# A change to a kernel

A Trainium2 kernel in raw Bass. Each change is traced through the code before it is run; then its result is given, and at the end why.

## The inputs

From the reference program:

~~~python
D_MODEL = 2048
BATCH = 1
SEQ = 256
DEPTH = 1
D_MIX = D_MODEL
SSD_WIDTH = D_MIX // 2
ATT_WIDTH = D_MIX - SSD_WIDTH
SSD_HEAD_DIM = 64
SSD_HEADS = SSD_WIDTH // SSD_HEAD_DIM
SSD_GROUPS = 2
SSD_STATE = 128
SSD_CHUNK = 128
CONV_WIDTH = 4
CONV_CH = SSD_WIDTH + 2 * SSD_GROUPS * SSD_STATE
ATT_HEAD_DIM = 64
ATT_HEADS = ATT_WIDTH // ATT_HEAD_DIM
ATT_KV_HEADS = 4
ATT_GROUP = ATT_HEADS // ATT_KV_HEADS
KV_WIDTH = ATT_KV_HEADS * ATT_HEAD_DIM
CMP_BLOCK = 32
CMP_STRIDE = 16
CMP_HIDDEN = 256
SEL_BLOCK = 64
N_SELECT = 16
WINDOW = 512
Q_BLOCK = 128
N_BRANCH = 3
ROPE_THETA = 500000.0
ROPE_DIM = ATT_HEAD_DIM // 4
D_FF = -((-8 * D_MODEL) // (3 * 256)) * 256
NORM_EPS = 1e-6
NEG_INF = -1e30
FORCE_SCORE = 1e4
IN_WIDTHS = (SSD_WIDTH, CONV_CH, SSD_HEADS, ATT_WIDTH, KV_WIDTH, KV_WIDTH, KV_WIDTH, KV_WIDTH, KV_WIDTH, KV_WIDTH, ATT_HEADS * N_BRANCH)
D_IN = sum(IN_WIDTHS)
D_MIX_2 = D_MODEL
D_FOX = D_MIX_2 // 2
D_HGRN = D_MIX_2 - D_FOX
FOX_HEADS = 8
def setup_inputs(seed=0):
    out = dict(first_inputs(seed))
    for name, value in second_inputs(seed + 1).items():
        if name != "x":
            out[name + "_2"] = value
    return out
def setup_inputs(seed=0):
    import zlib
    import numpy as np
    out = dict(_drawn_inputs(seed))
    spreads = {}
    factors = {'conv_b': 2.723,
     'cmp_pe_k': 8.0,
     'g_mix_pre_2': 2.698,
     'g_hgrn_out_2': 34.892,
     'g_mix_post_2': 32.732,
     'g_ffn_pre_2': 41.439,
     'conv_b_2': 40.329,
     'g_ffn_post_2': 187.303,
     'g_ple_in_2': 189.705,
     'g_ple_post_2': 200.0}
    for name, (base, spread) in spreads.items():
        noise = np.random.default_rng([zlib.crc32(name.encode()), seed]).standard_normal(out[name].shape)
        drawn = base * np.exp(spread * noise) if base else spread * noise
        out[name] = jnp.asarray(drawn.astype(out[name].dtype))
    for name, factor in factors.items():
        out[name] = (out[name] * factor).astype(out[name].dtype)
    return out
~~~

## The kernel

This version passes the check below. Parts that the changes do not touch are left out, as marked.

~~~python
from contextlib import ExitStack
import numpy as np
import concourse.bass as bass
from concourse import mybir
F32 = mybir.dt.float32
F32R = mybir.dt.float32r
U8 = mybir.dt.uint8
ALU = mybir.AluOpType
ACT = mybir.ActivationFunctionType
AX = mybir.AxisListType
ds = bass.ds
P = 128
TOK = 256
NT = TOK // P
D = 2048
# ... lines 16 to 43 left out
O2_HF, O2_HI, O2_HG = (O2_HQ + i * W2 for i in range(1, 4))
# ... lines 45 to 49 left out
NFF = FF // CW
# ... lines 51 to 124 left out
def two_blocks(nc, a, upto=99):
    G, WIDTH = plan()
    NSTEP = len(WIDTH)
    ctx = ExitStack()
    with ctx:
# ... lines 130 to 139 left out
        H = at("H", [P, NT, D], F32, o_h)
# ... lines 141 to 148 left out
        C = at("C", [P, C_N], F32, o_c)
# ... lines 150 to 160 left out
        SM = at("SM", [P, 16], F32, o_c)
# ... lines 162 to 166 left out
        GP = at("GP", [P, D], F32, o_c)
        o_gp = (o_c + 511) // 512 * 512
        o_b = o_gp + D * 4
        XN = at("XN", [P, NT, D], F32, o_b)
# ... lines 171 to 234 left out
        NM, SUM = AT[:, 96:160], AT[:, 160:224]
# ... lines 236 to 243 left out
        Z2 = at("Z2", [P, NT, D_IN2], F32, o_b)
# ... lines 245 to 248 left out
        LG = [Z2[:, :, O2_V:O2_V + W2], Z2[:, :, O2_HG:O2_HG + W2]]
# ... lines 250 to 261 left out
        SF_ = at("SF_", [P, 128], F32, o_y + 36864)
        HN = at("HN", [P, 64], F32, o_y + 37376)
        CUM = at("CUM", [P, NT, W2], F32, o_gp)
# ... lines 265 to 270 left out
        pt = ctx.enter_context(nc.psum_tensor("pt", [P, 4, CW], F32))
# ... lines 272 to 280 left out
        bc_landed, p_landed, cmpw_landed, gain_landed = sem("bc_landed"), sem("p_landed"), sem("cmpw_landed"), sem("gain_landed")
        out_landed = sem("out_landed")
        consts_set, vec_turned, vec_ready = sem("consts_set"), sem("vec_turned"), sem("vec_ready")
        ss1, root, rstd_ready = sem("ss1"), sem("root"), sem("rstd_ready")
# ... lines 285 to 287 left out
        h_ready, h_block, h_first = sem("h_ready"), sem("h_block"), sem("h_first")
# ... lines 289 to 320 left out
        hc_sum, hc_out, hq_turned, hq_out, hk_turned, hk_out = (
            sem("hc_sum"), sem("hc_out"), sem("hq_turned"), sem("hq_out"), sem("hk_turned"), sem("hk_out"))
# ... lines 323 to 329 left out
        tri64 = C[:, C_TRI64:C_TRI64 + P]
# ... lines 331 to 343 left out
        def chunks_read(eng, n):
            for t in range(NT):
                eng.wait_ge(chunk_out[t], n)
# ... lines 347 to 507 left out
        def _(act):
# ... lines 509 to 516 left out
            def split(n, d=0, w=None):
# ... lines 518 to 523 left out
                A(whi[:, n % RING, 0:w], raw[:, n % RING, 0:w], ACT.Copy).then_inc(hi_ready, 1)
# ... lines 525 to 544 left out
            def evac_copy(dst, g, scale=1.0):
                def f(c, dc, used):
# ... lines 547 to 553 left out
                    A(dst[:, 0, ds(dc * CW + g["chunks"][c][1], w)], pg[:, b, 0:w], ACT.Copy, scale=scale).then_inc(chunk_out[0], 1)
                return f
            def evac_in1(c):
# ... lines 557 to 561 left out
                A(in1_home(c)[:, 0], in1_bank(c, 0)[:, 0:w], ACT.Copy, scale=SM[:, 4:5]).then_inc(chunk_out[0], 1)
            def evac_squares(g, n0):
                def f(c, dc, used):
# ... lines 565 to 567 left out
                    for t in range(NT):
# ... lines 569 to 572 left out
                        A(JQ[:, t, :], pg[:, b + t, :], ACT.Square, accum_out=PS[:, t, c:c + 1]).then_inc(sq_ready, 1)
# ... lines 574 to 576 left out
            def take_root(i, n):
                act.wait_ge(ss1, i + 1)
                A(SM[:, 2:4], SM[:, 0:2], ACT.Sqrt, scale=1.0 / n, bias=EPSC[:, 0:1]).then_inc(root, 1)
            def norm(i, src, n, junk, dst):
                squares(i, src, junk)
                take_root(i, n)
                if dst is not None:
                    act.wait_ge(rstd_ready, i + 1)
                    A(dst, src, ACT.Copy, scale=SM[:, 4:5]).then_inc(xn0, 1)
# ... lines 586 to 612 left out
            def x_back(i):
# ... lines 614 to 617 left out
                A(XT[:, :, (1 - i) * CW:(2 - i) * CW], pt[:, 0:2, :], ACT.Copy).then_inc(xt_out, 1)
# ... lines 619 to 644 left out
            def states():
                act.wait_ge(st_sum, 1)
                A(STA[:], pt[:, 2:4, :], ACT.Copy).then_inc(st_ready, 1)
# ... lines 648 to 651 left out
            def hid_out():
                act.wait_ge(hid_turned, 1)
                hid_k, hid_v = (pt[:, b, 0:P].rearrange("p (m c) -> p m c", c=64) for b in (1, 0))
                A(HK[:], hid_k[:, :, 0:60], ACT.Copy).then_inc(hid_act, 1)
# ... lines 656 to 667 left out
            def q_copy(n):
# ... lines 669 to 674 left out
                A(dst, src, ACT.Copy).then_inc(q_out, 1)
            def k_copy(b):
                act.wait_ge(k_turned, b + 1)
                A(KTT[:, b], pt[:, 2:4, :].rearrange("p b (c n) -> p (b c) n", n=TOK), ACT.Copy).then_inc(k_out, 1)
# ... lines 679 to 685 left out
            def pc_copy(n):
                act.wait_ge(pc_turned, n + 1)
                if n == 0:
                    act.wait_ge(consts_set, 3)
                    A(PCT[:, 0].rearrange("p t k n -> p (t k n)"), pt[:, 2, :], ACT.Copy).then_inc(pct_ready, 1)
                else:
                    A(PCT[:, 1, n - 1].rearrange("p k n -> p (k n)"), misc[:, 0:TOK], ACT.Copy).then_inc(pct_ready, 1)
            def s_soft(u):
                nk = P * (1 + UNITS[u][1])
                act.wait_ge(s_max, u + 1)
                for j in range(4):
                    x = S[:, u % 3, j // 2, j % 2, 0:nk]
                    ins = A(x, x, ACT.Exp, bias=NM[:, 4 * u + j:4 * u + j + 1], scale=HD ** -0.5,
                            accum_out=SUM[:, 4 * u + j:4 * u + j + 1])
                ins.then_inc(s_exp, 1)
            def p_copy(v, kb):
# ... lines 702 to 704 left out
                A(PT[:, v % 2, kb], bank4(2), ACT.Copy).then_inc(p_out, 1)
            def o_high(v):
                b, t, kv = UNITS[v]
                act.wait_ge(o_sum, v + 1)
                A(OHA[:, 2 * kv:2 * kv + 2, t * P:(t + 1) * P], pt[:, 3, 0:TOK].rearrange("p (x n) -> p x n", x=2), ACT.Copy).then_inc(o_hi, 1)
            def side(n):
                if n in (2, 4):
                    prep(0, lambda k: V_ATTN + k, AH, 1 + n // 2)
                if n == 3:
                    for c in range(4):
                        act.wait_ge(x_landed[c], 16)
                    squares(0, H[:, 0, :], XN[:, 0, :])
                if n == 5:
                    take_root(0, D)
# ... lines 719 to 786 left out
                if n == 100:
                    act.wait_ge(ys_ready, 2)
                    norm(1, YS[:, 0, :], SSD_W, JUNK[:, 0, :], YS[:, 0, :])
# ... lines 790 to 795 left out
            def ffn(g, hooks, between):
                N, S_ = g["N"], g["S"]
                def pair(c, d, between={}):
                    for h in range(4):
                        hooks[h](c, d)
                        for j in range(4):
                            between.get(4 * h + j, no)()
                            split(N + c * 16 + 4 * (h + 1) + j, d * 16, CW)
                pair(0, 0, between)
                with act.Fori(0, NFF - 1) as i:
                    pair(1, i)
            def down(g, hooks, evac, between={}):
                N, S_, n = g["N"], g["S"], len(g["chunks"])
                for c in range(n):
                    for j in range(S_):
                        if c == 0 and j % 4 == 0 and j // 4 < len(hooks):
                            hooks[j // 4]()
                        between.get((c, j), no)()
# ... lines 814 to 816 left out
            def f1_hi(c, d):
                act.wait_ge(f_turned, c + d)
                A(FH[:, ds((d + c - 1) * 4, 4), :], pt[:, 0:2, :].rearrange("p b (c n) -> p (b c) n", n=TOK), ACT.Copy)\
                    .then_inc(f_hi, 1)
            def f1_silu(c, d):
                b = 2 * (F1["C"] % 2)
                act.wait_ge(step_used, F1["N"] + 16 * c + 8 + d * 16)
                if c:
                    chunks_read(act, F1["C"] + 2 * c + d * 2)
                else:
                    act.wait_ge(rstd_ready, 3)
                for t in range(NT):
                    A(SG[:, t, :], pg[:, b + t, :], ACT.Silu, scale=SM[:, 4 + t:5 + t]).then_inc(chunk_out[t], 1)
            def f2_up(c, d):
                act.wait_ge(step_used, F2["N"] + 16 * c + d * 16)
                act.wait_ge(c_sum, 2 * c - 1 + d * 2)
                A(UT[:], pt[:, :, TOK:2 * TOK], ACT.Copy).then_inc(chunk_out[0], 1)
# ... lines 834 to 843 left out
            def f2_gate(c, d):
                act.wait_ge(step_used, F2["N"] + 16 * c + 8 + d * 16)
                if c:
                    act.wait_ge(c_sum, 2 * c + d * 2)
                    A(UT[:], pg[:, :, TOK:2 * TOK], ACT.Copy).then_inc(chunk_out[0], 1)
                else:
                    b = 2 * (F2["C"] % 2)
                    A(UT[:, 0:2, :], pg[:, b, :].rearrange("p (i n) -> p i n", i=2), ACT.Copy).then_inc(chunk_out[0], 1)
            def f2_roots():
                act.wait_ge(rb_sum, 1)
                A(RB[:], pg[:, 2 * ((F2["C"] + 1) % 2), 0:TOK], ACT.Copy).then_inc(rb_out, 1)
            def f2_hi(c, d):
                act.wait_ge(c_prod, c + d)
                A(FH[:, ds((d + c - 1) * 4, 4), :], UC[:], ACT.Copy).then_inc(f_hi, 1)
# ... lines 858 to 864 left out
            def fox_q():
                act.wait_ge(fq_turned, 1)
                A(QF[:], pt[:].rearrange("p b (c n) -> p (b c) n", n=TOK), ACT.Copy).then_inc(fq_out, 1)
            def fox_log():
# ... lines 869 to 872 left out
            def fox_sums():
                act.wait_ge(fc_sum, 1)
                A(CB[:], pt[:].rearrange("p b (c n) -> p (b c) n", n=TOK), ACT.Copy, scale=-1.0).then_inc(fc_out, 1)
            def fox(u):
                if u < 8:
                    nk = P * (1 + FOX_UNITS[u][0])
                    act.wait_ge(fs_max, u + 1)
                    for j in range(2):
                        x = SF[:, u % 2, j, 0:nk]
                        ins = A(x, x, ACT.Exp, bias=SF_[:, 64 + 2 * u + j:65 + 2 * u + j], scale=1.0,
                                accum_out=SF_[:, 80 + 2 * u + j:81 + 2 * u + j])
                    ins.then_inc(fs_exp, 1)
                if 1 <= u < 9:
                    t = FOX_UNITS[u - 1][0]
                    act.wait_ge(fp_turned, u)
                    if u >= 3:
                        act.wait_ge(fo_sum, u - 2)
                    A(PF[:, (u - 1) % 2, :, 0:t + 1, :],
                      bank4(2).rearrange("p (j k) n -> p j k n", j=2)[:, :, 0:t + 1, :], ACT.Copy).then_inc(fp_out, 1)
            mix2 = lambda c: lambda: prep(4, lambda k: None, OHF if c < 2 else OHG, c, 0 if c < 2 else 8)
            f = Z2[:, :, O2_HF:O2_HF + W2]
            tmp = LG[0]
            def hgrn_sig():
                chunks_read(act, G["in2"]["C"] + HF_IN)
                A(KB, f, ACT.Sigmoid, scale=-1.0).then_inc(hg_sig, 1)
            def hgrn_log():
                act.wait_ge(act_chain, chain[0])
# ... lines 900 to 906 stand in the diff
            def lv_decay(l):
                act.wait_ge(lv_diff, l + 1)
                if l == 0:
                    x = LG[0][:, 1].rearrange("p (h a n) -> p h a n", h=8, a=2)
                    A(x[:, :, 0, :], CUM[:, 1].rearrange("p (h a n) -> p h a n", h=8, a=2)[:, :, 0, :], ACT.Exp)
                    A(LG[0][:, 0], LG[0][:, 0], ACT.Exp)
                    A(x[:, :, 1, :], x[:, :, 1, :], ACT.Exp).then_inc(lv_exp, 1)
                elif l == 1:
                    x, y = halves(LG[1], 64), halves(CUM[:], 64)
                    A(x[:, :, :, 0, :], x[:, :, :, 0, :], ACT.Exp)
                    A(x[:, :, :, 1, :], y[:, :, :, 1, :], ACT.Exp).then_inc(lv_exp, 1)
                else:
                    A(LG[l % 2], LG[l % 2], ACT.Exp).then_inc(lv_exp, 1)
            def lv_copy(l):
                act.wait_ge(lv_sum, l + 2)
                b = lv_bank(l)
                if l == 0:
                    A(HX[:], pt[:, 0:2, :].rearrange("p b (h n) -> p (b h) n", n=P), ACT.Copy).then_inc(lv_copied, 1)
# ... lines 925 to 929 left out
                for m in range(64 // w):
                    r = slice(2 * w * m, 2 * w * m + w)
                    ins = A(dst[r, :, 2 * w * m + w:2 * w * (m + 1)], src[r, :, w * m:w * (m + 1)], ACT.Copy)
                ins.then_inc(lv_copied, 1)
            def ho_squares():
                act.wait_ge(ho_sum, 1)
                for t in range(NT):
                    A(SQ[:, t].rearrange("p (h n) -> p h n", n=P), ho_banks(t), ACT.Square).then_inc(ho_out, 1)
# ... lines 938 to 940 left out
            def hg_gate(i):
                chunks_read(act, G["in2"]["C"] + HG0_IN + i)
                x = Z2[:, :, O2_HG + i * CW:O2_HG + (i + 1) * CW]
# ... lines 944 to 946 left out
            A(EPSC[:, 3:4], EPSC[:, 0:1], ACT.Copy)
# ... lines 948 to 957 left out
                    evac_in1(n // 8)
                split(RING + n)
            f1_in = lambda c: lambda: prep(2, lambda k: V_FFN + k, AH, c)
            if upto < 8: return
            def norm_ffn1():
                chunks_read(act, F1["C"])
                squares(2, H[:, 0, :], XN[:, 0, :])
            ffn(F1, [no, after(f1_hi), f1_silu, no], {2: f1_in(3), 4: norm_ffn1, 6: lambda: take_root(2, D)})
            if upto < 9: return
            in2 = lambda c: lambda: prep(3, lambda k: V_GMIX + k, AH, c)
            down(G["down1"], [no, lambda: f1_hi(NFF, 0)], no, {(1, 2): in2(0), (2, 2): in2(1), (3, 2): in2(2)})
# ... lines 969 to 982 stand in the diff
                if 2 <= l + 1 < 8:
                    between[at_step(lv_start(l) + 3)] = lambda l=l: lv_decay(l + 1)
                if l < 3:
                    between[at_step(lv_start(l) + 4)] = lambda l=l: lv_copy(l)
            between.update({at_step(fox_start(u) + 1): lambda u=u: fox(u) for u in range(10)})
            stream(G["in2"], evac_copy(Z2, G["in2"], SM[:, 4:5]), between, loop=False)
            if upto < 13: return
            between = {1: lambda: hg_gate(1), 4: mix2(2), 6: mix2(3)}
            evac = evac_squares(G["out2"], 0)
            for i in range(30):
                between.get(i, no)()
# ... lines 994 to 998 left out
            take_root(5, D)
            f2_in = lambda c: lambda: prep(5, lambda k: V_GFFN + k, AH, c)
            def norm_ffn2():
                act.wait_ge(h_block, 4)
                for t in range(NT):
                    ins = A(XN[:, t, :], H[:, t, :], ACT.Square, accum_out=SM[:, t:t + 1])
                ins.then_inc(ss1, 1)
                take_root(6, D)
# ... lines 1007 to 1013 left out
            def p_parts():
                act.wait_ge(p_tr, 1)
                A(PH[:], pt[:, 3, :].rearrange("p (k n) -> p k n", k=2), ACT.Copy).then_inc(p_hi, 1)
            g = G["down2"]
            S_ = g["S"]
            evac = evac_squares(g, 8)
            hooks = {0: lambda: f2_up(NFF, 0), 4: lambda: f2_conv_up(NFF, 0), 12: lambda: f2_hi(NFF, 0), S_ + 2: p_parts}
            for i in range(4 * S_ - 2):
                hooks.get(i, no)()
# ... lines 1023 to 1027 left out
            take_root(7, D)
            if upto < 18: return
            p0, g = G["proj"], G["ple"]
            def e_copy(c):
                act.wait_ge(step_used, p0["N"] + c + 1)
                for t in range(NT):
                    A(E[:, t, c * CW:(c + 1) * CW], e_bank(c, t), ACT.Copy).then_inc(e_out, 1)
            ple_in = lambda c: lambda: prep(6, lambda k: V_GPLE + k, OH2, c)
            def norm_ple():
                act.wait_ge(h_block, 8)
                for t in range(NT):
                    ins = A(FO[:, t, :], H[:, t, :], ACT.Square, accum_out=SM[:, t:t + 1])
                ins.then_inc(ss1, 1)
                take_root(8, D)
# ... lines 1042 to 1053 left out
            between = {(0, 2): ple_in(2), (0, 4): ple_in(3), (0, 5): norm_ple}
            def gate_out(c, t):
# ... lines 1056 to 1062 left out
                A(GS[:, t, :], pg[:, b + t, :], ACT.Sigmoid, scale=SM[:, 4 + t:5 + t]).then_inc(chunk_out[t], 1)
            def e_squares(c, t):
                act.wait_ge(e_ready, 2 * c + t + 1)
                act.wait_ge(sq_ready, 16 + 2 * c)
                A(JQ[:, t, :], E[:, t, c * CW:(c + 1) * CW], ACT.Square, accum_out=PS[:, t, c:c + 1]).then_inc(sq_ready, 1)
            for c in range(4):
                for j in range(8):
                    between.get((c, j), no)()
# ... lines 1071 to 1083 left out
            take_root(9, D)
        @block.vector
        def _(dve):
# ... lines 1087 to 1101 left out
            def stream(g, evac, between={}, loop=True):
                S_, N, n = g["S"], g["N"], len(g["chunks"])
                def one(c, dc, dn):
                    for j in range(S_):
                        if isinstance(dc, int):
                            between.get((c, j), no)()
# ... lines 1108 to 1121 left out
            def evac_copy(dst, g, scaled=False):
                def f(c, dc, used):
# ... lines 1124 to 1127 left out
                    if scaled:
                        ins = V.tensor_scalar(x, pg[:, b + 1, 0:w], SM[:, 5:6], None, ALU.mult)
# ... lines 1130 to 1133 left out
            def evac_in1(c):
# ... lines 1135 to 1137 left out
                V.tensor_scalar(in1_home(c)[:, 1], in1_bank(c, 1)[:, 0:w], SM[:, 5:6], None, ALU.mult).then_inc(chunk_out[1], 1)
            def evac_gained(dst, g, n0):
                def f(c, dc, used):
                    b = 2 * ((g["C"] + c) % 2)
                    if c == 0:
                        dve.wait_ge(gain_landed, 32 if n0 == 0 else 48)
                    for t in range(NT):
                        dve.wait_ge(sq_ready, n0 + 2 * c + t + 1)
                        ins = V.tensor_tensor(dst[:, t, c * CW:(c + 1) * CW], pg[:, b + t, :], GP[:, c * CW:(c + 1) * CW], ALU.mult)
# ... lines 1147 to 1149 left out
                    V.memset(SM[:, 12:13], 0.0).then_inc(gained, 1)
                return f
            def evac_add(g):
                def f(c, dc, used):
                    b = 2 * ((g["C"] + c) % 2)
                    dve.wait_ge(step_used, used)
                    for t in range(NT):
                        x = H[:, t, ds(dc * CW + c * CW, CW)]
# ... lines 1158 to 1166 left out
            def rstd(i, n, before=False):
                if i not in (5, 7, 9):
                    dve.wait_ge(root, i + 1)
                link(V.tensor_scalar(SM[:, 6:8], SM[:, 0:2], -0.5 / n, -0.5 * EPS, ALU.mult, ALU.add))
                dve.wait_ge(root, i + 1)
                inverse(SM[:, 4:6], SM[:, 6:8], SM[:, 2:4], SM[:, 8:10], SM[:, 10:12], SM[:, 4:6] if before else None)\
                    .then_inc(rstd_ready, 1)
                dve.wait_ge(rstd_ready, i + 1)
            def squares(i, src, junk):
                V.tensor_tensor_reduce(junk, src, src, 1.0, 0.0, ALU.mult, ALU.add, SM[:, 1:2]).then_inc(ss1, 1)
            def norm(i, src, n, junk, dst, before=False):
                squares(i, src, junk)
                rstd(i, n, before)
                if dst is not None:
                    V.tensor_scalar(dst, src, SM[:, 5:6], None, ALU.mult).then_inc(xn1, 1)
            def post_sums(n):
                dve.wait_ge(sq_ready, n)
                V.tensor_reduce(SM[:, 0:2], PS[:], AX.X, ALU.add).then_inc(ss1, 1)
                dve.wait_ge(ss1, {8: 6, 16: 8, 24: 10}[n])
# ... lines 1186 to 1534 left out
            def fox_abs():
                chunks_read(dve, G["in2"]["C"] + F_IN)
                v, e = SF_[:, 0:16], SF_[:, 16:32]
                b8 = bc(BV[:, B_BF:B_BF + 8].unsqueeze(1), 2, 8)
                link(V.tensor_tensor(v.rearrange("p (t h) -> p t h", t=2), Z2[:, :, O2_F:O2_F + 8], b8, ALU.add))
                V.scalar_tensor_tensor(e, v, -1.0, v, ALU.mult, ALU.max).then_inc(lf_ready, 1)
            def fox_log():
# ... lines 1542 to 1575 left out
            def hgrn_min():
                f = Z2[:, :, O2_HF:O2_HF + W2]
                dve.wait_ge(hg_ln, 1)
                V.tensor_scalar(f, f, 0.0, None, ALU.min).then_inc(hg_lf, 1)
            def hgrn_logf():
                f = Z2[:, :, O2_HF:O2_HF + W2]
# ... lines 1582 to 1586 left out
            def lv_differ(l):
                if l == 0:
                    dve.wait_ge(hc_out, 1)
                    dve.wait_ge(hg_lf, 2)
                    x0, c0 = (y[:, 0].rearrange("p (n b) -> p n b", b=64) for y in (LG[0], CUM))
                    link(V.tensor_tensor(x0, c0[:, :, 63:64].to_broadcast([P, 16, 64]), c0, ALU.subtract))
                    x0, c0 = (y[:, 0].rearrange("p (h a n) -> p h a n", h=8, a=2) for y in (LG[0], CUM))
                    V.tensor_tensor(x0[:, :, 0, :], x0[:, :, 0, :], c0[:, :, 1, 63:64].to_broadcast([P, 8, 64]), ALU.add)
                    x1, c1 = (y[:, 1].rearrange("p (h a n) -> p h a n", h=8, a=2) for y in (LG[0], CUM))
# ... lines 1596 to 1598 left out
                x, c = halves(LG[l % 2], b), halves(CUM[:], b)
# ... lines 1600 to 1619 left out
            def lv_diagonal():
# ... lines 1621 to 1651 left out
            def hg_times(i):
                dve.wait_ge(hg_silu, i + 1)
                y = YO[:, :, i * CW:(i + 1) * CW]
                V.tensor_tensor(y, y, Z2[:, :, O2_HG + i * CW:O2_HG + (i + 1) * CW], ALU.mult).then_inc(yg_ready, 1)
# ... lines 1656 to 1676 left out
                if n % 8 == 7 and n < 96:
                    evac_in1(n // 8)
                if n - 96 in HALF_ENDS:
                    evac_out1(HALF_ENDS[n - 96], 0, n + 1)
            f1_in = lambda c: lambda: prep(2, lambda k: V_FFN + k, AH, AL, c)
            if upto < 8: return
            def norm_ffn1():
                chunks_read(dve, F1["C"])
                squares(2, H[:, 1, :], XN[:, 1, :])
            ffn(F1, [after(f1_h), after(f1_lo), no, no], {2: f1_in(3), 4: norm_ffn1, 6: lambda: rstd(2, D)})
            if upto < 9: return
            in2 = lambda c: lambda: prep(3, lambda k: V_GMIX + k, AH, AL, c)
# ... lines 1689 to 1708 stand in the diff
                between[at_step(lv_start(l))] = lambda l=l: lv_times(l)
                if 2 <= l + 1 < 8:
                    between[at_step(lv_start(l) + 1)] = lambda l=l: lv_differ(l + 1)
                if l >= 3:
                    between[at_step(lv_start(l) + 3)] = lambda l=l: lv_take(l)
            between.update({at_step(fox_start(u)): lambda u=u: fox(u) for u in range(10)})
            stream(G["in2"], evac_copy(Z2, G["in2"], True), between, loop=False)
            if upto < 13: return
            between = {2: lambda: hg_times(1), 4: mix2(2), 6: mix2(3)}
            evac = evac_gained(MIX, G["out2"], 0)
            for i in range(30):
                between.get(i, no)()
# ... lines 1721 to 1726 left out
            rstd(5, D)
# ... lines 1728 to 1741 left out
            ffn(F2, [after(f2_up), after(f2_conv_up), after(lambda c, d: (f2_gate(c, d), f2_lo(c, d))), after(f2_conv_gate)],
                {2: f2_in(2), 3: last_add, 4: f2_in(3), 7: lambda: rstd(6, D), 13: f2_gate_first, 15: lambda: f2_conv_gate(0, 0)})
# ... lines 1744 to 1747 left out
            S_ = g["S"]
            evac = evac_gained(FO, g, 8)
            hooks = {0: lambda: f2_up(NFF, 0), 4: lambda: f2_conv_up(NFF, 0), 12: lambda: f2_lo(NFF, 0), S_ + 2: p_parts}
            for i in range(4 * S_ - 2):
                hooks.get(i, no)()
# ... lines 1753 to 1760 left out
            rstd(7, D)
# ... lines 1762 to 1777 left out
            between = {(0, 2): ple_in(2), (0, 4): ple_in(3), (0, 7): lambda: rstd(8, D)}
# ... lines 1779 to 1782 left out
            def e_gained(c, t):
                if c == 0 and t == 0:
                    dve.wait_ge(gain_landed, 64)
                    dve.wait_ge(e_out, 8)
                dve.wait_ge(e_ready, 2 * c + t + 1)
                V.tensor_tensor(FO[:, t, c * CW:(c + 1) * CW], E[:, t, c * CW:(c + 1) * CW], GP[:, c * CW:(c + 1) * CW], ALU.mult)\
                    .then_inc(gained, 1)
            for c in range(4):
                for j in range(8):
                    between.get((c, j), no)()
# ... lines 1793 to 1797 left out
            rstd(9, D)
# ... lines 1799 to 1802 left out
        def _(pe):
# ... lines 1804 to 1822 left out
            def chunk(g, c, j0=0, j1=None, dc=0, dn=0, hi=AH, lo=AL, before=None):
                C_ = g["C"] + c
                w = g["chunks"][c][2]
                for j in range(j0, g["S"] if j1 is None else j1):
                    if j == 0 and (C_ >= 2 or not isinstance(dc, int)):
                        chunks_read(pe, C_ - 1 + dc)
                    if before:
                        before(j)
                    step(g["N"] + c * g["S"] + j, dn, 2 * (C_ % 2), SK * j, w, j == 0, j == g["S"] - 1, hi, lo)
            def halved(g, hi, lo, c, j0, j1, n0, first, before):
                C_ = g["C"] + c
                for j in range(j0, j1):
                    if j == first:
                        chunks_read(pe, C_ - 1)
                    before(j)
# ... lines 1838 to 1881 left out
            def h_tiles(kt, t):
                return H[:, t, kt * P:(kt + 1) * P]
            def mix2_tiles(k, t):
                return YF[:, t, k * P:(k + 1) * P] if k < 8 else YO[:, t, (k - 8) * P:(k - 7) * P]
            def first(p, src, quarter, hi, lo, g, when={0: (0, 1), 1: (2,), 3: (3,)}):
                def before(j):
# ... lines 1888 to 1891 left out
                chunk(g, 0, hi=hi, lo=lo, before=before)
            def last_quarter(g, p):
                def before(j):
                    if j == 2:
                        chunks_read(pe, g["C"] + 4)
                        turn(p, h_tiles, 3)
                    pe.wait_ge(a_lo, quarters(p) + j + 1)
                return before
            def turning(g, p, c):
                def before(j):
                    if j == 2:
                        chunks_read(pe, g["C"] + c)
# ... lines 1904 to 1984 left out
            def cs(i):
# ... lines 1986 to 1990 left out
                for t in range(NT):
                    for x in range(4):
                        c0 = t * P + x * 32
                        ins = by_columns(32, dst[:, c0:c0 + 32], q[:, x, t * P:(t + 1) * P], KCB[:, 2 * i + x // 2, :])
                ins.then_inc(cs_sum, 1)
            def pc_turn(i, ts, dst):
# ... lines 1997 to 2002 left out
                for n, t in enumerate(ts):
                    for k in range(2):
                        c0 = (2 * n + k) * P
# ... lines 2006 to 2133 left out
            def side(n):
# ... lines 2135 to 2199 left out
                if n in (110, 114, 122):
                    c = (110, 114, 122).index(n)
                    chunks_read(pe, G["out1"]["C"] + c + 1)
                    turn(2, h_tiles, c)
            F1, F2 = G["ffn1"], G["ffn2"]
            def f1_turn(c, d):
                chunks_read(pe, F1["C"] + 2 * c + d * 2)
# ... lines 2207 to 2212 left out
            def f1_pair(c, d):
# ... lines 2214 to 2218 left out
                else:
                    chunk(F1, 0, before=last_quarter(G["out1"], 2))
                chunk(F1, 2 * c + 1, dc=dc, dn=dn)
            def f2_step(n, d, k, i, o, both, first, last):
                kt, r, p = SK * ((n - F2["N"]) % 8) + k, n % RING, slice(k * CW + i * P, k * CW + (i + 1) * P)
# ... lines 2224 to 2230 left out
            def f2_chunk(c, m, d, j0=0, j1=8, before=no):
                place = (pg, pt)[m]
                b = 2 * (F2["C"] % 2)
                for j in range(j0, j1):
                    if j == 0:
                        chunks_read(pe, F2["C"] + 2 * c + m - 1 + d * 2)
                    before(j)
# ... lines 2238 to 2246 left out
            def f2_roots():
                pe.wait_ge(rstd_ready, 7)
                chunks_read(pe, F2["C"])
                for t in range(NT):
                    o = pg[:, 2 * ((F2["C"] + 1) % 2), t * P:(t + 1) * P]
                    ins = mm(o, bc(SM[:, 4 + t:5 + t], P), ident, start=True, stop=True)
                ins.then_inc(rb_sum, 1)
            def f2_pair(c, d):
# ... lines 2255 to 2257 left out
                else:
                    f2_chunk(0, 0, 0, before=lambda j: post_turns(5, AH, AL, 0, j, 1))
# ... lines 2260 to 2284 left out
            def down(g, turn_last, f0, before):
# ... lines 2286 to 2291 left out
                for c in range(1, 4):
                    two = g is G["down2"] and c == 3
                    chunk(g, c, 0, g["S"] - 2 if two else g["S"], hi=FH, lo=FL, before=before(c))
                if two:
                    last_two(g["end"] - 2, 2 * ((g["C"] + 3) % 2), FKT - 2 * SK, FH, FL)
            def fox_q():
                chunks_read(pe, G["in2"]["C"] + Q_IN)
                pe.wait_ge(lv_taken, 6)
                pe.wait_ge(lv_copied, 3)
                for h in range(8):
                    for t in range(NT):
                        ins = tr(pt[:, h // 2, (h % 2) * TOK + t * P:(h % 2) * TOK + (t + 1) * P], Z2[:, t, h * P:(h + 1) * P], ident)
                ins.then_inc(fq_turned, 1)
            def fox_k():
                chunks_read(pe, G["in2"]["C"] + K_IN)
                pe.wait_ge(fq_out, 1)
                for h in range(8):
                    for t in range(NT):
                        ins = tr(pt[:, h // 2, (h % 2) * TOK + t * P:(h % 2) * TOK + (t + 1) * P],
                                 Z2[:, t, O2_K + h * P:O2_K + (h + 1) * P], ident)
# ... lines 2312 to 2323 left out
            def fox(u):
                if u == 0:
                    pe.wait_ge(ho_read, 2)
                if u == 2:
                    chunks_read(pe, G["in2"]["C"] + V0_IN)
                if u == 6:
                    chunks_read(pe, G["in2"]["C"] + V_IN)
# ... lines 2331 to 2348 left out
                if u >= 2:
# ... lines 2350 to 2352 left out
                    if v >= 1:
                        pe.wait_ge(fo_out, v)
                    for j in range(2):
                        o = O2_V + (2 * hp + j) * P
                        for kb in range(1 + t):
                            ins = mm(pt[:, 3, j * P:(j + 1) * P], PF[:, v % 2, j, kb, :], Z2[:, kb, o:o + P],
                                     start=kb == 0, stop=kb == t)
                    ins.then_inc(fo_sum, 1)
            def head_place(t, h):
                return pt[:, 2 * t + h // 4, (h % 4) * P:(h % 4 + 1) * P]
            def hgrn_sums():
# ... lines 2364 to 2371 stand in the diff
                for t in range(NT):
                    for h in range(8):
                        ins = tr(head_place(t, h), KB[:, t, h * P:(h + 1) * P], ident)
                ins.then_inc(hk_turned, 1)
            def hgrn_q():
                chunks_read(pe, G["in2"]["C"] + HQ_IN)
                pe.wait_ge(hk_out, 1)
                for t in range(NT):
                    for h in range(8):
                        ins = tr(head_place(t, h), Z2[:, t, O2_HQ + h * P:O2_HQ + (h + 1) * P], ident)
                ins.then_inc(hq_turned, 1)
            def lv_diagonal():
                pe.wait_ge(hq_out, 1)
                for t in range(NT):
                    for h in range(8):
                        k, q = HKT[:, t, h * P:(h + 1) * P], HQ[:, t, h * P:(h + 1) * P]
                        for m in range(4):
                            r = slice(32 * m, 32 * m + 32)
                            ins = mm(head_place(t, h)[r, r], k[:, r], q[:, r], start=True, stop=True)
                ins.then_inc(lv_sum, 1)
            def lv_level(l):
                pe.wait_ge(lv_mul, l + 1)
                if l <= 1:
                    pe.wait_ge(lv_taken, 1)
                elif l <= 4:
                    pe.wait_ge(lv_copied, l - 1)
                else:
                    pe.wait_ge(lv_taken, l - 3)
                if l == 0:
                    for h in range(8):
                        ins = mm(head_place(0, h), LG[0][:, 0, h * P:(h + 1) * P], LG[0][:, 1, h * P:(h + 1) * P], start=True, stop=True)
                elif l <= 2:
                    b = LEVELS[l - 1]
                    for t in range(NT):
                        for h in range(8):
                            g = LG[l % 2][:, t, h * P:(h + 1) * P]
                            o = pt[:, lv_bank(l) + t, h * 64:(h + 1) * 64]
                            for m in range(64 // b):
                                k0 = 2 * b * m
                                ins = mm(o[k0:k0 + b, b * m:b * (m + 1)], g[:, k0:k0 + b], g[:, k0 + b:k0 + 2 * b],
                                         start=True, stop=True)
                else:
                    b = LEVELS[l - 1]
                    for t in range(NT):
                        for h in range(8):
                            g = LG[l % 2][:, t, h * P:(h + 1) * P]
                            q = g.rearrange("p (m a b) -> p m a b", a=2, b=b)[:, :, 1, :]
                            o = pt[:, lv_bank(l) + t, h * 64:(h + 1) * 64]
                            for m in range(4):
                                r = slice(32 * m, 32 * m + 32)
                                ins = mm(o[r, 16 * m:16 * m + 16], g[:, r], q[:, 16 * m // b:16 * (m + 1) // b, :], start=True, stop=True)
                ins.then_inc(lv_sum, 1)
            def hgrn_out():
                chunks_read(pe, G["in2"]["C"] + HI_IN)
                pe.wait_ge(fc_out, 1)
                pe.wait_ge(lv_taken, 6)
                for t in range(NT):
                    for h in range(8):
                        v = [Z2[:, i, O2_HI + h * P:O2_HI + (h + 1) * P] for i in range(NT)]
                        if t:
                            mm(head_place(t, h), HX[:, h, :], v[0], start=True, stop=False)
                        ins = mm(head_place(t, h), HS[:, t, h * P:(h + 1) * P], v[t], start=not t, stop=True)
# ... lines 2434 to 2454 left out
            def out1(c, j0, j1, n0):
                def before(j):
# ... lines 2457 to 2459 left out
                halved(G["out1"], (OHS, OHA), (OLS, OLA), c, j0, j1, n0, 4 if c < 2 else 0, before)
            out1(0, 4, 8, -4)
            out1(1, 4, 8, 0)
            out1(0, 0, 4, 8)
            out1(1, 0, 4, 12)
            out1(2, 0, 8, 16)
            out1(3, 0, 8, 24)
            if upto < 8: return
            pairs(f1_pair)
            if upto < 9: return
            down(G["down1"], lambda: f1_turn(NFF, 0), 0, lambda c: turning(G["down1"], 3, c))
            if upto < 10: return
            chunk(G["in2"], 0, before=last_quarter(G["down1"], 3))
# ... lines 2473 to 2479 stand in the diff
                turn(4, mix2_tiles, c)
            stream(G["in2"], hooks, loop=False)
            if upto < 13: return
            def out2(c, j0, j1, n0, before=no):
                halved(G["out2"], (OHF, OHG), (OLF, OLG), c, j0, j1, n0, 0, before)
            def hgrn_turn(c):
                pe.wait_ge(yg_ready, c - 1)
                turn(4, mix2_tiles, c)
            def ready(j):
                pe.wait_ge(a_lo, quarters(4) + j + 1)
            def turn_late(j):
# ... lines 2491 to 2501 left out
            def turn_p(c):
                def before(j):
# ... lines 2504 to 2509 left out
                return before
# ... lines 2511 to 2514 left out
            def proj(c):
                if c in (0, 3):
                    chunks_read(pe, p0["C"] - (1 if c == 0 else 0))
# ... lines 2518 to 2539 left out
            for c in range(4):
# ... lines 2541 to 2545 left out
                else:
                    chunks_read(pe, p0["C"] + c - 1)
# ... lines 2548 to 2562 left out
def at_step(n):
    return divmod(n, KT // SK)
def lv_start(l):
    return 48 + 4 * l
# ... lines 2567 to 2580 left out
def kernel(**inputs):
# ... lines 2582 to 2588 left out
    a["out"] = nc.dram_tensor("out", (1, TOK, D), F32, kind="ExternalOutput").ap()
# ... lines 2590 to 2592 left out
~~~

## The check

Each version is built for the chip and then run in the instruction-level simulator with its race detector on. The run must end, and the outputs must be finite and agree with the reference within bounds. A version can fail by a data race, a semaphore race, a deadlock, NaN or inf, wrong values, a read of memory that it has not written, or a refusal by the build. The simulator fills memory that was never written with NaN and refuses most reads of bytes that still belong to an earlier tile. The race detector takes semaphore waits and drains, with what follows from them, as order. Queue order serves between TensorE's matmuls and transposes, except in the row-tile case below; on another engine it does not order a compute instruction's write after an earlier compute instruction's read, whatever the distance. It also counts as data races, when nothing orders them, two engines on one PSUM bank and 32-partition quadrant, reads included; two matmuls from different row tiles of one tiling mode into one bank and quadrant; and two Pool instructions in which different Q7 cores both read or both write the same 16 partitions, the cores being counted from each operand's start partition. A wait on an engine's compute instruction covers its earlier compute instructions. Most reads of SBUF or PSUM bytes last written under another tensor's name are refused, padding included.

## Change 1, to the kernel above

~~~diff
--- before.py
+++ after.py
@@ -900,7 +900,10 @@
                 A(tmp, tmp, ACT.Ln, bias=1.0).then_inc(hg_ln, 1)
             def hgrn_sums():
                 act.wait_ge(hc_sum, 1)
-                A(CUM[:].rearrange("p t n -> p (t n)"), pt[:].rearrange("p b n -> p (b n)"), ACT.Copy).then_inc(hc_out, 1)
+                for t in range(NT):
+                    ins = A(CUM[:, t].rearrange("p (h a n) -> p a h n", h=8, a=2),
+                            pt[:, 2 * t:2 * t + 2, :].rearrange("p a (h n) -> p a h n", h=8), ACT.Copy)
+                ins.then_inc(hc_out, 1)
             def hgrn_q():
                 act.wait_ge(hq_turned, 1)
                 A(HQ[:].rearrange("p t n -> p (t n)"), pt[:].rearrange("p b n -> p (b n)"), ACT.Copy).then_inc(hq_out, 1)
@@ -969,14 +972,20 @@
             if upto < 10: return
             def norm_final():
                 chunks_read(act, G["in2"]["C"])
-                norm(3, H[:, 0, :], D, XN[:, 0, :], None)
+                for t in range(NT):
+                    ins = A(XN[:, t, :], H[:, t, :], ACT.Square, accum_out=SM[:, t:t + 1])
+                ins.then_inc(ss1, 1)
+                take_root(3, D)
             def norm_mix():
-                act.wait_ge(h_ready, 1)
-                norm(4, H[:, 0, :], D, XN[:, 0, :], None)
+                for t in range(NT):
+                    act.wait_ge(h_ready, t + 1)
+                    ins = A(XN[:, t, :], H[:, t, :], ACT.Square, accum_out=SM[:, t:t + 1])
+                ins.then_inc(ss1, 1)
+                take_root(4, D)
             between = {(0, 2): in2(3), (0, 3): norm_final, (0, 6): norm_mix,
                        (2, 1): hgrn_sig, (2, 3): lambda: link(A(tmp, f, ACT.Abs)),
                        (2, 5): lambda: link(A(tmp, tmp, ACT.Exp, scale=-1.0)), (2, 7): hgrn_log, (4, 2): hgrn_sums, (5, 4): hgrn_q,
-                       (6, 5): fox_log, (5, 3): lambda: lv_decay(0), (5, 6): lambda: lv_decay(1),
+                       (9, 5): fox_log, (5, 3): lambda: lv_decay(0), (5, 6): lambda: lv_decay(1),
                        (10, 2): fox_q, (11, 1): fox_sums, (11, 5): ho_squares, (11, 7): ho_root,
                        (14, 2): lambda: hg_gate(0), (14, 5): mix2(0), (14, 7): mix2(1)}
             for l in range(8):
@@ -1689,20 +1698,14 @@
             down(G["down1"], [lambda: f1_h(NFF, 0), lambda: f1_lo(NFF, 0)], evac_add(G["down1"]),
                  {(1, 2): in2(0), (2, 2): in2(1), (3, 2): in2(2)})
             if upto < 10: return
-            def norm_final():
-                chunks_read(dve, G["in2"]["C"])
-                norm(3, H[:, 1, :], D, XN[:, 1, :], None)
-            def apply_final():
-                dve.wait_ge(gain_landed, 16)
-                for t in range(NT):
-                    ins = V.scalar_tensor_tensor(H[:, t, :], H[:, t, :], SM[:, 4 + t:5 + t], GP[:], ALU.mult, ALU.mult)
-                ins.then_inc(h_ready, 1)
-            def norm_mix():
-                dve.wait_ge(h_ready, 1)
-                norm(4, H[:, 1, :], D, XN[:, 1, :], None, before=True)
-            between = {(0, 2): in2(3), (0, 3): norm_final, (0, 4): apply_final, (0, 6): norm_mix,
+            def apply_final(t):
+                if t == 0:
+                    rstd(3, D)
+                    dve.wait_ge(gain_landed, 16)
+                V.scalar_tensor_tensor(H[:, t, :], H[:, t, :], SM[:, 4 + t:5 + t], GP[:], ALU.mult, ALU.mult).then_inc(h_ready, 1)
+            between = {(0, 2): in2(3), (0, 4): lambda: apply_final(0), (0, 5): lambda: apply_final(1), (0, 7): lambda: rstd(4, D, before=True),
                        (3, 1): hgrn_min, (3, 4): hgrn_logf, (4, 6): hgrn_k, (5, 1): lambda: lv_differ(0), (5, 3): lambda: lv_differ(1),
-                       (5, 4): fox_abs, (5, 7): lv_diagonal, (6, 6): fox_log,
+                       (5, 4): fox_abs, (5, 7): lv_diagonal, (9, 6): fox_log,
                        (10, 5): fox_k, (11, 5): ho_gain, (11, 6): ho_sums, (12, 1): ho_norm,
                        (14, 3): lambda: hg_times(0), (14, 5): mix2(0), (14, 7): mix2(1)}
             for l in range(8):
@@ -2364,8 +2367,10 @@
                 pe.wait_ge(hg_lf, 2)
                 for t in range(NT):
                     for h in range(8):
-                        c0 = O2_HF + h * P
-                        ins = mm(head_place(t, h), Z2[:, t, c0:c0 + P], tri64, start=True, stop=True)
+                        for c in (0, 64):
+                            for a in range(2):
+                                r, c0 = slice(64 * a, 64 * a + 64), O2_HF + h * P + c
+                                ins = mm(pt[c:c + 64, 2 * t + a, h * 64:(h + 1) * 64], Z2[r, t, c0:c0 + 64], tri64[r, r], start=True, stop=True)
                 ins.then_inc(hc_sum, 1)
             def hgrn_k():
                 pe.wait_ge(hc_out, 1)
@@ -2473,7 +2478,7 @@
             hooks = {(4, 1): hgrn_sums, (4, 5): hgrn_k, (5, 3): hgrn_q, (5, 6): lv_diagonal,
                      (10, 1): fox_q, (10, 4): fox_k, (10, 7): lambda: fox_sums(0), (11, 0): lambda: fox_sums(4), (11, 4): hgrn_out,
                      (14, 4): lambda: fox_turn(0), (14, 6): lambda: fox_turn(1)}
-            hooks.update({at_step(lv_start(l) + 2): lambda l=l: lv_level(l) for l in range(8)})
+            hooks.update({at_step(lv_start(l) + (3 if l < 3 else 2)): lambda l=l: lv_level(l) for l in range(8)})
             hooks.update({at_step(fox_start(u)): lambda u=u: fox(u) for u in range(10)})
             def fox_turn(c):
                 pe.wait_ge(fo_out, 8)
~~~

### Trace

1. Hunks in order.
   - ACT `hgrn_sums`: one copy `pt`→`CUM` becomes two permuting copies, still one `hc_out`.
   - ACT `norm_final`/`norm_mix`: both token halves are squared on ACT, touching `XN`, `SM[:,0:2]`, `ss1` and `h_ready`.
   - ACT `fox_log`: (6,5) to (9,5).
   - DVE: both `norm`s go; `apply_final(t)` at (0,4) and (0,5) increments `h_ready` twice; `rstd(4)` moves to (0,7); `fox_log` moves from (6,6) to (9,6).
   - PE `hgrn_sums`: each 128x128 product becomes four 64x64 products.
   - PE hooks: `lv_level` for l<3 moves from offset 2 to 3.

2. PE products. For t=0, h=0, c=0, a=0: stationary `Z2[0:64, 0, O2_HF:+64]`, moving `tri64[0:64,0:64]`, output `pt[0:64, 0, 0:64]`. For a=1 the rows are 64:128 and the bank is 1. For c=64 the output partitions are 64:128. Last trip t=1, h=7, c=64, a=1: `pt[64:128, 3, 448:512]`. Both inputs start on the same partition, 0 or 64, and the output starts at 0 or 64, which are legal tile positions. N=64 stays inside a bank.

3. Do different row tiles meet in one bank and quadrant? Row tile a writes only bank 2t+a: banks 0 and 2 get rows 0:64, banks 1 and 3 get rows 64:128. The two column tiles of one bank lie in quadrants 0-1 and 2-3. No bank and quadrant sees two row tiles here. The next writer of `pt`, `hgrn_k`, first waits `hc_out`.

4. Does `start=True` on every product lose data? The Trainium skill's PSUM page says that a first matmul clears bits, not data, and then overwrites its own outputs. No product accumulates on another, so earlier columns keep their values. Each bank gets 8 x 64 = 512 columns on both partition halves, so nothing read later is unwritten.

5. Are the dropped cross products zero? The content of `tri64` is left out. `lv_differ(0)` forms `c0[:, :, 63:64] - c0` in blocks of 64 and adds `c0[:, :, 1, 63:64]` to the first half, which is right only for sums that restart every 64 tokens. The old full product with `tri64` gave those sums, so its off-diagonal 64-blocks are zero. The split is equal in value.

6. ACT copy: destination `CUM[:, t]` as (h a n) viewed p a h n, shape 2,8,64; source banks 2t+a as (h n), also 2,8,64. Element (a,h,n) goes to column 128h+64a+n, which is token 64a+n of head h, the old layout. `hc_out` sits on the second copy and a wait on it covers the first. `CUM` lies over `GP`: the last GP reader is `apply_final(1)`, earlier on DVE than `hgrn_logf`. `hg_lf` 2, then `hc_sum`, order the new writes after it.

7. `ss1` counts. Norms 0, 1 and 2 bring it to 3. `norm_final` increments to 4 and `take_root(3)` waits for 4; `norm_mix` increments to 5 and `take_root(4)` waits for 5. The following `post_sums(8)` expects 6. The totals agree. ACT has already waited for 3 in `take_root(2)`, so different increments cannot meet that wait.

8. `H[:,1,:]` is now read by ACT. `chunks_read(act, G["in2"]["C"])` waits on both `chunk_out` semaphores, hence on the last `down1` evacuation of both halves. The same wait orders DVE's earlier reads of `SM[:,0:2]` in `rstd(2)` before ACT rewrites them.

9. `XN[:,1]` changes engine. DVE's earlier junk write incremented `ss1` to 3, which ACT waited for. The second pass over XN follows the `ss1`>=4 wait. XN shares `o_b` with Z2: 16384 bytes, which fall in Z2's token half 0, evacuated by ACT. `take_root(4)` waits for `ss1` 5 on ACT, so both junk writes are complete before that evacuation. Z2's half 1 begins beyond, since its row holds over 7000 floats.

10. First rstd: `rstd(3)` is not in (5,7,9), so it waits `root`>=4 before reading SM[:,0:2]. `root` covers both Squares and the Sqrt. `apply_final(0)` then overwrites `H[:,0]`, `apply_final(1)` overwrites `H[:,1]`; ACT's reads of both precede `root` 4. PE's transposes of H quarter 3 feed `in2(3)` at (0,2), which stands before on DVE; its wait is in left-out lines that the change does not touch.

11. Second norm. ACT writes `SM[:,0:1]` after `h_ready`>=1, itself after DVE's `rstd(3)` read. Half 1 waits `h_ready`>=2. Can `rstd(4)` overwrite `SM[:,4:6]` while `apply_final(1)` still reads `SM[:,5:6]`? DVE order alone would not close that. `rstd(4)` waits `root`>=5, that Sqrt follows ACT's wait `h_ready`>=2, and this is `apply_final(1)`'s completion. Closed. ACT's rewrite of SM[:,2:4] is likewise behind `h_ready`.

12. Waiting cycle in chunk 0? ACT (0,3) gives root 4 to DVE (0,4); DVE (0,4) and (0,5) give `h_ready` 1 and 2 to ACT (0,6); ACT (0,6) gives root 5 to DVE (0,7). Positions only rise. `rstd(4)` still precedes the chunk-0 evacuation. Other waiters of `h_ready` are not printed.

13. `lv_level` slots: steps 51, 55, 59, then 62, 66, 70, 74, 78. ACT `lv_copy(l)` at 52, 56, 60 waits `lv_sum` l+2, one step later than PE's position. DVE `lv_differ(2)` at 53 and `lv_differ(3)` at 57 come after levels 0 at 51 and 1 at 55. Level 2 at 59 waits `lv_copied` 1 from 52; level 3 at 62 waits 2 from 56; level 4 at 66 waits 3 from 60. No backward wait.

14. Key collisions: ACT (9,5) is 77, with decays at 55 to 75 and copies at 52, 56, 60. DVE (9,6) is 78, with times up to 76, differ up to 73, take at 63 to 79 by fours. PE keys are distinct from (5,6), step 46, and (10,1), step 81. None overwrites another near there; `fox_start` is left out.

15. `fox_log`: `SF_` is still filled at (5,4) and the sums start at PE (10,7), after 77 and 78. The chain value in `hgrn_log` at (2,7) is taken long before. The body of `fox_log` is left out, so an alias of its output with a buffer live in between cannot be tested.

16. Weighing: the riskiest new access is the row-tiled product into `pt`, closed by bank `2 * t + a`, followed by the `SM[:,4:6]` rewrite, closed by `act.wait_ge(h_ready, t + 1)` through `root`. No printed line leads to a failure; the remaining doubt is in unseen users of `h_ready` and in `fox_log`. The forecast is a pass.

Verdict before the run: it passes the check (chance of passing: 83 in 100).

### Result

The version passed the check. It also gave the right result on a Trainium2 chip.

## Why change 1 passed

A near version deadlocked:

~~~text
DeadlockException: Deadlock detected!
simulate(): machine quiescent with 54 timeline(s) still parked — deadlock:
  core 0 I-1070: parked on SemWait { wait: SyncWait { sync_type: semaphore, id: 105, ant_name: Some("lo_ready"), wait_mode: sem_ge_imm, wait_value: Some(484), wait_reg: None }, receive_overhead_ns: 0 }
  core 0 I-13362: parked on SemWait { wait: SyncWait { sync_type: semaphore, id: 217, ant_name: Some("lf_ready"), wait_mode: sem_ge_imm, wait_value: Some(2), wait_reg: None }, receive_overhead_ns: 29 }
[cut]
~~~

From that version to this one:

~~~diff
--- before.py
+++ after.py
@@ -986,5 +986,5 @@
                        (2, 1): hgrn_sig, (2, 3): lambda: link(A(tmp, f, ACT.Abs)),
                        (2, 5): lambda: link(A(tmp, tmp, ACT.Exp, scale=-1.0)), (2, 7): hgrn_log, (4, 2): hgrn_sums, (5, 4): hgrn_q,
-                       (9, 6): fox_log, (5, 3): lambda: lv_decay(0), (5, 6): lambda: lv_decay(1),
+                       (9, 5): fox_log, (5, 3): lambda: lv_decay(0), (5, 6): lambda: lv_decay(1),
                        (10, 2): fox_q, (11, 1): fox_sums, (11, 5): ho_squares, (11, 7): ho_root,
                        (14, 2): lambda: hg_gate(0), (14, 5): mix2(0), (14, 7): mix2(1)}
@@ -1706,5 +1706,5 @@
             between = {(0, 2): in2(3), (0, 4): lambda: apply_final(0), (0, 5): lambda: apply_final(1), (0, 7): lambda: rstd(4, D, before=True),
                        (3, 1): hgrn_min, (3, 4): hgrn_logf, (4, 6): hgrn_k, (5, 1): lambda: lv_differ(0), (5, 3): lambda: lv_differ(1),
-                       (5, 4): fox_abs, (5, 7): lv_diagonal, (9, 7): fox_log,
+                       (5, 4): fox_abs, (5, 7): lv_diagonal, (9, 6): fox_log,
                        (10, 5): fox_k, (11, 5): ho_gain, (11, 6): ho_sums, (12, 1): ho_norm,
                        (14, 3): lambda: hg_times(0), (14, 5): mix2(0), (14, 7): mix2(1)}
~~~

The place that could most easily have broken is the slot of DVE's `fox_log` in the `between` dictionary. The literal is built first. The loop then assigns `between[at_step(lv_start(l) + 3)] = lambda l=l: lv_take(l)` for l from 3 to 7. `lv_start(l)` is `48 + 4 * l` and a chunk has 8 steps, so these keys are steps 63, 67, 71, 75 and 79, and 79 is `(9, 7)`.

The near version placed `fox_log` at `(9, 7)`. The assignment for l = 7 replaced it, so DVE never issued that routine. `fox_abs` at `(5, 4)` gives `lf_ready` one printed increment. The message shows an instruction parked on `lf_ready` at 2, which fits a second increment inside the lost routine. That body and the waiting line are left out, so this link is likely, not printed. The `lo_ready` wait at 484 is likely a consequence of the same stall, since the message does not name the pair.

In this version `(9, 6): fox_log` is step 78. The loop's DVE keys nearest it are `lv_times(7)` at 76 and `lv_take(7)` at 79, so the entry survives the loop; the `fox_start` keys of the later `update` are not printed.

The deciding rule comes from the code: a later assignment to a Python dictionary key silently replaces the earlier callback, together with its waits and increments.

The trace in hindsight. The forecast was right. Step 14 decided the case: it put DVE's `(9, 6)` at 78 and the takes "at 63 to 79 by fours", which is exactly the key that swallowed `fox_log` in the near version. The closes in steps 3, 7 and 11 also hold: one row tile per bank, `ss1` at 4 and then 5, and `root` 5 behind `h_ready` 2. Step 5 inferred the content of `tri64` from its use. Steps 10, 12, 14 and 15 rested partly on left-out lines. The pass settles, for the simulator, the unprinted users of `h_ready`, the keys from `fox_start` and a possible alias in `fox_log`. The correct chip result supports the values there.

To carry over. When a callback in a dictionary schedule is moved, convert its key and every key that later loops or `update` calls assign into step numbers, and check that none coincides, because an overwritten entry drops its semaphore increments without any error.
